# Two-layer transformer with three attention groups and a squared-ReLU feed-forward block

A Trainium2 kernel in Tile, and a series of changes to it. Each change is traced through the code, then its result is given.

Each layer is a list of weight units; `sp` loads a unit into a `raw` tile, `act` and `dve` split it into `hi` and `lo` halves, and PE multiplies these with split activations into `acc` and `att` banks of PSUM. The main loop gives every unit one slot with the steps PE work, "pre", "mid", "post", evacuation and "ext", and `at` hangs the norms, rotary embeddings and attention heads on these steps. Under `tc.manual_schedule()` each engine's instructions stand in the order of the code, and the build adds the semaphores between engines. Every SBUF tile takes a slot of its tag at its first write, and a slot is handed on only when all accesses to its old tile are done. The residual stream stays in the eight `xt` tiles, which are normalised and stored at the end.

## The inputs

The reference program's inputs, by name, type and shape:

~~~text
x: float32 [1, 256, 2048]
ln1_g: float32 [2, 2048]
w_in: float32 [2, 2048, 4608]
g_q_a: float32 [2, 448]
w_uq: float32 [2, 448, 768]
g_kv_a: float32 [2, 512]
w_ukv: float32 [2, 512, 1024]
g_qn_b: float32 [2, 128]
g_kn_b: float32 [2, 128]
g_out: float32 [2, 2048]
w_out: float32 [2, 2048, 2048]
ln2_g: float32 [2, 2048]
w_ff1: float32 [2, 2048, 8192]
w_ff2: float32 [2, 8192, 2048]
ln_f_g: float32 [2048]
~~~

## The kernel

This version passes the check below.

~~~python
import math
from collections import defaultdict
from contextlib import ExitStack
import concourse.bass as bass
import concourse.tile as tile
from concourse import mybir
from concourse.masks import make_identity
from concourse._compat import with_exitstack
F32 = mybir.dt.float32
F32R = mybir.dt.float32r
AF = mybir.ActivationFunctionType
ALU = mybir.AluOpType
AX = mybir.AxisListType
PSUM = bass.MemoryType.PSUM
P = 128
T = 256
D = 2048
KT = 16
DEPTH = 2
EPS = 1e-6
NG = 58
HL_BUFS = 5
RAW_BUFS = 3
WARM = 12
def split_chunks(n):
    return [n] if n <= 1024 else [n // 2, n // 2]
GROUP = {"s": 0, "a": 0, "b": 0, "u": 1, "v": 0, "c": 0, "o": 2, "p": 2, "w": 2, "f": 3, "g": 4}
NGROUP = 5
def layer_units():
    names = [f"s{c}" for c in range(4)] + [f"a{m}" for m in range(4, 8)]
    names += ["b0", "b1", "un", "b2", "b3", "ur", "b4", "b5", "uk", "b6", "b7", "uv"]
    names += [f"v{k}" for k in range(8)]
    names += [f"c{m}" for m in range(12)]
    names += [f"o{m}" for m in range(8)]
    names += [f"p{m}" for m in range(8, 16)]
    names += [f"w{j}" for j in range(4)]
    for q in range(4):
        names += [f"f{16 * q + m}" for m in range(16)]
        names += [f"g{16 * q + m}" for m in range(16)]
    cols = {"ur": 1024, "o": 1280, "w": 1536}
    return [(n, cols.get(n, cols.get(n[0], 2048))) for n in names]
UNITS = layer_units()
POS = {n: i for i, (n, _) in enumerate(UNITS)}
X2_ORDER = list(range(8, 16)) + list(range(8))
@with_exitstack
def kernel_body(
    ctx: ExitStack,
    tc: tile.TileContext,
    xin: bass.AP,
    ws: list,
    gains: bass.AP,
    tabs: bass.AP,
    out: bass.AP,
):
    nc = tc.nc
    pe, act, dve, pool, sp = nc.tensor, nc.scalar, nc.vector, nc.gpsimd, nc.sync
    ctx.enter_context(tc.manual_schedule())
    const = ctx.enter_context(tc.tile_pool(name="const", bufs=1))
    sb = ctx.enter_context(tc.tile_pool(name="sb", bufs=1))
    ps = ctx.enter_context(tc.tile_pool(name="ps", bufs=1, space=PSUM))
    uid = [0]
    def nm(s):
        uid[0] += 1
        return f"{s}_{uid[0]}"
    def ring(dt=F32):
        return sb.tile([P, 512], dt, tag="ring", name=nm("ring"), bufs=24)
    def hxt():
        return sb.tile([P, 512], F32R, tag="hx", name=nm("hx"), bufs=16)
    def t1k():
        return sb.tile([P, T], F32, tag="t", name=nm("t"), bufs=9)
    def z2():
        return sb.tile([P, 512], F32, tag="z2", name=nm("z2"), bufs=4)
    def stat(n):
        return sb.tile([P, n], F32, tag=f"st{n}", name=nm("st"), bufs=8)
    def accbank():
        return ps.tile([P, 512], F32, tag="acc", name=nm("acc"), bufs=4)
    def attbank():
        return ps.tile([P, 512], F32, tag="att", name=nm("att"), bufs=3)
    units = [(l,) + u for l in range(DEPTH) for u in UNITS]
    chunks = []
    unit_chunks = []
    off = defaultdict(int)
    unit_src = []
    for u, (l, name, n) in enumerate(units):
        ids = []
        g = l * NGROUP + GROUP[name[0]]
        unit_src.append((g, off[g], n))
        off[g] += P * n
        o = 0
        for c in split_chunks(n):
            ids.append(len(chunks))
            chunks.append((u, o, c))
            o += c
        unit_chunks.append(ids)
    raw_t, hi_t, lo_t = {}, {}, {}
    loaded = [0]
    splitted = [0]
    def load_part(u, c0, c1):
        g, o, n = unit_src[u]
        if c0 == 0:
            raw_t[u] = sb.tile([P, 2048], F32, tag="raw", name=nm("raw"), bufs=RAW_BUFS)
        src = ws[g][o:o + P * n].rearrange("(p n) -> p n", n=n)
        sp.dma_start(out=raw_t[u][:, c0:c1], in_=src[:, c0:c1])
    def load_to(u):
        while loaded[0] < min(u, len(units)):
            load_part(loaded[0], 0, unit_src[loaded[0]][2])
            loaded[0] += 1
    def split_to(c):
        while splitted[0] < min(c, len(chunks)):
            k = splitted[0]
            u, o, n = chunks[k]
            load_to(u + 1)
            t = raw_t[u][:, o:o + n]
            hi = sb.tile([P, 1024], F32R, tag="hi", name=nm("hi"), bufs=HL_BUFS)
            lo = sb.tile([P, 1024], F32R, tag="lo", name=nm("lo"), bufs=HL_BUFS)
            act.activation(out=hi[:, :n], in_=t, func=AF.Copy)
            dve.tensor_tensor(out=lo[:, :n], in0=t, in1=hi[:, :n].bitcast(F32), op=ALU.subtract)
            hi_t[k], lo_t[k] = hi, lo
            splitted[0] += 1
            if k == unit_chunks[u][-1]:
                load_to(u + 1 + RAW_BUFS)
    ones = const.tile([P, P], F32, name="ones")
    pool.memset(ones, 1.0)
    small = ps.tile([P, 512], F32, name="small")
    for _ in range(WARM):
        pe.matmul(small[:, :P], ones, ones, start=True, stop=True)
    g_sb = const.tile([P, 2 * NG + 16], F32, name="g_sb")
    act.dma_start(out=g_sb, in_=gains)
    xt = [const.tile([P, 2 * T], F32, name=f"xt{g}") for g in range(8)]
    for g in range(8):
        sp.dma_start(out=xt[g], in_=xin[g])
        if g < 4:
            load_part(g // 2, (g % 2) * 1024, (g % 2 + 1) * 1024)
            loaded[0] = g // 2 + 1
        elif g == 4:
            load_to(RAW_BUFS)
    ident = const.tile([P, P], F32, name="ident")
    make_identity(nc, ident)
    nhalf = const.tile([P, 16], F32, name="nhalf")
    pool.memset(nhalf, -0.5)
    def xs(m):
        return xt[m // 2][:, (m % 2) * T:(m % 2 + 1) * T]
    def gcol(l, base, k):
        c = l * NG + base + k
        return g_sb[:, c:c + 1]
    G_LN1, G_LN2, G_OUT, G_QA, G_KVA, G_QN, G_KN = 0, 16, 32, 48, 52, 56, 57
    def scaled_split(dst, src, g):
        act.activation(out=dst[:, :T], in_=src, func=AF.Copy, scale=g)
        dve.scalar_tensor_tensor(out=dst[:, T:], in0=src, scalar=g, in1=dst[:, :T].bitcast(F32),
                                 op0=ALU.mult, op1=ALU.subtract)
    def new_acc():
        return sb.tile([P, T], F32, tag="sacc", name=nm("sacc"), bufs=3)
    def add_sq(acc, src, first, n=P):
        if first:
            pool.tensor_tensor(out=acc[:n], in0=src, in1=src, op=ALU.mult)
            return
        s = sb.tile([P, 512], F32, tag="sq", name=nm("sq"), bufs=2)
        pool.tensor_tensor(out=s[:n, :T], in0=src, in1=src, op=ALU.mult)
        pool.tensor_tensor(out=acc[:n], in0=acc[:n], in1=s[:n, :T], op=ALU.add)
    nsum = [0]
    def sums_tile():
        nsum[0] += 1
        c = 16 * (nsum[0] % 8)
        return small[:, c:c + 16]
    def token_sums(b, col, src):
        for tb in range(2):
            pe.matmul(b[:, col + tb:col + tb + 1], src[:, tb * P:(tb + 1) * P], ones[:, 0:1],
                      start=True, stop=True)
    def rsqrt_mean(sums, n, w):
        ms = stat(w)
        r = stat(w)
        dve.tensor_scalar(out=ms, in0=sums, scalar1=1.0 / n, scalar2=EPS, op0=ALU.mult, op1=ALU.add)
        pool.tensor_tensor(out=r, in0=ms, in1=nhalf[:, :w], op=ALU.pow)
        return r
    def bcast_diag(r):
        d = t1k()
        for i in range(2):
            dve.tensor_scalar(out=d[:, i * P:(i + 1) * P], in0=ident, scalar1=r[:, i:i + 1], scalar2=None,
                              op0=ALU.mult)
        return d
    def bcast_mm(d, b=None):
        if b is None:
            b = small[:, T:]
        for i in range(2):
            pe.matmul(b[:, i * P:(i + 1) * P], ones, d[:, i * P:(i + 1) * P], start=True, stop=True)
        return b
    def bcast_copy(b):
        t = rb_tile()
        act.activation(out=t, in_=b, func=AF.Copy)
        return t
    def rb_tile():
        return sb.tile([P, T], F32, tag="rb", name=nm("rb"), bufs=3)
    def zevac(acc, dst):
        t = t1k()
        act.activation(out=t, in_=acc[:, T:], func=AF.Copy)
        dve.tensor_tensor(out=dst, in0=acc[:, :T], in1=t, op=ALU.add)
    def resid3(acc, m):
        t = t1k()
        act.activation(out=t, in_=acc[:, T:], func=AF.Copy)
        dve.tensor_tensor(out=xs(m), in0=acc[:, :T], in1=xs(m), op=ALU.add)
        pool.tensor_tensor(out=xs(m), in0=xs(m), in1=t, op=ALU.add)
    def resid(acc, m):
        dve.tensor_tensor(out=xs(m), in0=acc[:, :T], in1=xs(m), op=ALU.add)
        dve.tensor_tensor(out=xs(m), in0=acc[:, T:], in1=xs(m), op=ALU.add)
    sched = defaultdict(list)
    nslots = len(units)
    per_layer = nslots // DEPTH
    slot_pe = {}
    slot_ev = {}
    def wtile(i, t, w=P):
        ids = unit_chunks[i]
        per = chunks[ids[0]][2] // w
        c = ids[t // per]
        o = (t % per) * w
        return hi_t[c][:, o:o + w], lo_t[c][:, o:o + w]
    def mm_tile(i, t0, srcs, acc):
        n = len(srcs)
        for k in range(n):
            h, lo = wtile(i, t0 + k)
            s = srcs[k]
            pe.matmul(acc, h, s, start=k == 0, stop=False)
            pe.matmul(acc[:, T:], lo, s[:, :T], start=False, stop=k == n - 1)
    def layer(l):
        base = l * per_layer
        st = layer_state[l]
        def at(name, pos, f, d=0):
            i = POS[name] if isinstance(name, str) else name
            sched[base + i + d, pos].append(f)
        def define(name, f, e):
            slot_pe[base + POS[name]], slot_ev[base + POS[name]] = f, e
        hx = st["hx"]
        def load_tables():
            st["ta"] = ring()
            act.dma_start(out=st["ta"], in_=tabs[0])
            st["tb"] = ring()
            act.dma_start(out=st["tb"], in_=tabs[1])
        def gain_tables():
            for k, gi in (("tbq", G_QN), ("tbk", G_KN)):
                t = ring()
                dve.tensor_scalar(out=t, in0=st["tb"], scalar1=gcol(l, gi, 0), scalar2=None, op0=ALU.mult)
                st[k] = t
        def rope32(z, tab):
            zc = z.rearrange("p (a t) -> p a t", t=T)
            t2 = z2()
            c = tab[:, 0:T].unsqueeze(1).to_broadcast([P, 2, T])
            s_ = tab[:, T:2 * T].unsqueeze(1).to_broadcast([P, 2, T])
            v2 = t2.rearrange("p (a t) -> p a t", t=T)
            for eng, d, s in ((dve, 96, 64), (pool, 0, 32), (pool, 32, 0), (pool, 64, 96)):
                eng.tensor_tensor(out=v2[d:d + 32], in0=zc[s:s + 32], in1=s_[s:s + 32], op=ALU.mult)
            pool.tensor_tensor(out=zc, in0=zc, in1=c, op=ALU.mult)
            return z, t2
        def rope_add(t1, t2):
            dve.tensor_tensor(out=t1, in0=t1, in1=t2, op=ALU.add)
            return t1
        def split_tile(z, eng):
            hi, lo = ring(F32R), ring(F32R)
            act.activation(out=hi, in_=z, func=AF.Copy)
            eng.tensor_tensor(out=lo, in0=z, in1=hi.bitcast(F32), op=ALU.subtract)
            return hi, lo
        def gemm_acc(name, t0, srcs, acc=None):
            if acc is None:
                acc = accbank()
            mm_tile(base + POS[name], t0, srcs, acc)
            return acc
        at("s1", "post", load_tables)
        at("s3", "post", gain_tables)
        def a_ev(m, acc):
            st["z", m] = t1k()
            zevac(acc, st["z", m])
        def a_hi(m):
            z = st["z", m]
            d = ring(F32R)
            st.setdefault("cq" if m < 4 else "ckv", []).append(d)
            g = gcol(l, G_QA, m) if m < 4 else gcol(l, G_KVA, m - 4)
            act.activation(out=d[:, :T], in_=z, func=AF.Copy, scale=g)
        def a_lo(m):
            z = st["z", m]
            d = st["cq"][m] if m < 4 else st["ckv"][m - 4]
            g = gcol(l, G_QA, m) if m < 4 else gcol(l, G_KVA, m - 4)
            dve.scalar_tensor_tensor(out=d[:, T:], in0=z, scalar=g, in1=d[:, :T].bitcast(F32),
                                     op0=ALU.mult, op1=ALU.subtract)
            if m == 3:
                st["kr"] = sb.tile([P, T], F32, tag="kr", name=nm("kr"), bufs=1)
                dve.tensor_copy(out=st["kr"][64:128], in_=z[64:128])
        def a_sq(m):
            z = st["z", m]
            if m % 4 == 0:
                st["accq" if m < 4 else "acckv"] = new_acc()
            if m == 3:
                add_sq(st["accq"], z[0:64], False, 64)
            else:
                add_sq(st["accq" if m < 4 else "acckv"], z, m % 4 == 0)
        for m in range(8):
            for f in (a_hi, a_lo, a_sq):
                at("s3" if m < 4 else f"a{m}", "post", lambda f=f, m=m: f(m), 1)
        def mk_s(c):
            def f():
                if c == 0:
                    st["accs"] = [accbank() for _ in range(4)]
                for k in range(4):
                    s = hx[4 * c + k]
                    for m in range(4):
                        h, lo = wtile(base + POS[f"s{c}"], 4 * k + m)
                        a = st["accs"][m]
                        pe.matmul(a, h, s, start=c + k == 0, stop=False)
                        pe.matmul(a[:, T:], lo, s[:, :T], start=False, stop=c + k == 6)
            def e():
                if c == 3:
                    for m in range(4):
                        a_ev(m, st["accs"][m])
            define(f"s{c}", f, e)
        def mk_a(m):
            def f():
                st["acc"] = gemm_acc(f"a{m}", 0, hx, attbank() if m < 6 else None)
            define(f"a{m}", f, lambda: a_ev(m, st["acc"]))
        for m in range(4):
            mk_s(m)
            mk_a(4 + m)
        def sums(key, *srcs):
            def f():
                b = st["sum_" + key] = sums_tile()
                for i, s in enumerate(srcs):
                    token_sums(b, 2 * i, s())
            return f
        def diag(key):
            def f():
                st["diag"] = bcast_diag(st[key])
            return f
        def bmm():
            st["bc"] = bcast_mm(st["diag"])
        def bcp(key):
            def f():
                st[key] = bcast_copy(st["bc"])
            return f
        def r1_fin():
            r1 = st["r1"] = rsqrt_mean(st["sum_x"][:, 0:2], D, 2)
            st["r1sq"], st["r1h"] = stat(2), stat(2)
            dve.tensor_tensor(out=st["r1sq"], in0=r1, in1=r1, op=ALU.mult)
            dve.tensor_scalar(out=st["r1h"], in0=r1, scalar1=1.0 / math.sqrt(128), scalar2=None, op0=ALU.mult)
        at("a6", "ext", sums("x", lambda: st["accx"]))
        at("a7", "pre", r1_fin)
        at("a7", "post", diag("r1"))
        at("a7", "ext", bmm)
        at("b0", "pre", bcp("r1b"))
        def kpe():
            z, ta = st["kr"], st["ta"]
            k = ring(F32R)
            t1, t2 = t1k(), t1k()
            pool.tensor_tensor(out=t1[64:128], in0=z[64:128], in1=ta[64:128, 0:T], op=ALU.mult)
            dve.tensor_tensor(out=t2[64:96], in0=z[96:128], in1=ta[96:128, T:], op=ALU.mult)
            dve.tensor_tensor(out=t2[96:128], in0=z[64:96], in1=ta[64:96, T:], op=ALU.mult)
            dve.tensor_tensor(out=t1[64:128], in0=t1[64:128], in1=t2[64:128], op=ALU.add)
            dve.tensor_tensor(out=t1[64:128], in0=t1[64:128], in1=st["r1b"][64:128], op=ALU.mult)
            dve.tensor_copy(out=t1[0:64], in_=t1[64:128])
            act.activation(out=k[:, :T], in_=t1, func=AF.Copy)
            dve.tensor_tensor(out=k[:, T:], in0=t1, in1=k[:, :T].bitcast(F32), op=ALU.subtract)
            st["kpe"] = k
        at("b0", "post", kpe)
        def rq_fin():
            b = st["sum_q"]
            t, r = stat(4), stat(4)
            dve.scalar_tensor_tensor(out=t[:, 0:2], in0=b[:, 0:2], scalar=1.0 / 448, in1=st["r1sq"],
                                     op0=ALU.mult, op1=ALU.mult)
            dve.scalar_tensor_tensor(out=t[:, 2:4], in0=b[:, 2:4], scalar=1.0 / 512, in1=st["r1sq"],
                                     op0=ALU.mult, op1=ALU.mult)
            dve.tensor_scalar(out=t, in0=t, scalar1=EPS, scalar2=None, op0=ALU.add)
            pool.tensor_tensor(out=r, in0=t, in1=nhalf[:, :4], op=ALU.pow)
            st["rq_r"] = r
        def rq_fin2():
            r = st["rq_r"]
            st["rqh"], st["rkv"] = stat(2), stat(2)
            dve.scalar_tensor_tensor(out=st["rqh"], in0=r[:, 0:2], scalar=1.0 / math.sqrt(192), in1=st["r1"],
                                     op0=ALU.mult, op1=ALU.mult)
            dve.tensor_tensor(out=st["rkv"], in0=r[:, 2:4], in1=st["r1"], op=ALU.mult)
        at("b0", "ext", sums("q", lambda: st["accq"], lambda: st["acckv"]))
        at("b1", "pre", rq_fin)
        at("b1", "post", rq_fin2)
        at("b1", "post", diag("rkv"))
        at("b1", "ext", bmm)
        at("un", "pre", bcp("rkvb"))
        def mk_b(m):
            def f():
                st["acc"] = gemm_acc(f"b{m}", 0, hx)
            def e():
                if m == 0:
                    st["bq"] = []
                    st["ssb"] = stat(16)
                if m % 2 == 0:
                    st["zb"] = z2()
                zevac(st["acc"], st["zb"][:, (m % 2) * T:(m % 2 + 1) * T])
            define(f"b{m}", f, e)
        for m in range(8):
            mk_b(m)
        def b_sq():
            s = st["sqb"] = sb.tile([P, 512], F32, tag="sq", name=nm("sq"), bufs=2)
            pool.tensor_tensor(out=s, in0=st["zb"], in1=st["zb"], op=ALU.mult)
        def b_rope(p):
            st["br", p] = rope32(st["zb"], st["tbq"] if p < 3 else st["tbk"])
        def b_rope2(p):
            z = rope_add(*st["br", p])
            if p < 3:
                st["bq"].append(split_tile(z, pool))
            else:
                st["zk"] = z
        def b_sum_copy(p):
            dve.tensor_copy(out=st["ssb"][:, 4 * p:4 * p + 4], in_=st["sum_b"][:, 0:4])
        for p, name in enumerate(("un", "ur", "uk", "uv")):
            at(name, "pre", b_sq)
            at(name, "mid", lambda p=p: b_rope(p))
            at(name, "pre", lambda p=p: b_rope2(p), 2)
            at(name, "ext", sums("b", lambda: st["sqb"], lambda: st["sqb"][:, T:]))
            at(name, "pre", lambda p=p: b_sum_copy(p), 1)
        def rb_fin():
            ssv = st["ssb"].rearrange("p (h t) -> p h t", t=2)
            t, r = stat(16), stat(16)
            tv = t.rearrange("p (h t) -> p h t", t=2)
            r1sq = st["r1sq"].unsqueeze(1).to_broadcast([P, 8, 2])
            dve.scalar_tensor_tensor(out=tv, in0=ssv, scalar=1.0 / 128, in1=r1sq, op0=ALU.mult, op1=ALU.mult)
            dve.tensor_scalar(out=t, in0=t, scalar1=EPS, scalar2=None, op0=ALU.add)
            pool.tensor_tensor(out=r, in0=t, in1=nhalf[:, :16], op=ALU.pow)
            st["rb_r"] = r
        def rb_fin2():
            rv = st["rb_r"].rearrange("p (h t) -> p h t", t=2)
            r1 = st["r1"].unsqueeze(1)
            rs = st["rbh"] = stat(16)
            rsv = rs.rearrange("p (h t) -> p h t", t=2)
            dve.scalar_tensor_tensor(out=rsv[:, 0:6], in0=rv[:, 0:6], scalar=1.0 / math.sqrt(128),
                                     in1=r1.to_broadcast([P, 6, 2]), op0=ALU.mult, op1=ALU.mult)
            dve.tensor_tensor(out=rsv[:, 6:8], in0=rv[:, 6:8], in1=r1.to_broadcast([P, 2, 2]), op=ALU.mult)
            st["rk0"], st["rk1"] = rs[:, 12:14], rs[:, 14:16]
        def kb_diag():
            st["kd"] = [bcast_diag(st["rk0"]), bcast_diag(st["rk1"])]
        def kb_mm():
            b = st["kb"] = attbank()
            for j in range(2):
                bcast_mm(st["kd"][j], b[:, j * T:(j + 1) * T])
        def kb_scale():
            dve.tensor_tensor(out=st["zk"], in0=st["kb"], in1=st["zk"], op=ALU.mult)
            st["bq"].append(split_tile(st["zk"], dve))
        at("v0", "pre", rb_fin)
        at("v1", "post", rb_fin2)
        at("v1", "post", kb_diag)
        at("v1", "ext", kb_mm)
        at("v2", "pre", kb_scale)
        def un_pe():
            st["accs"] = [gemm_acc("un", 4 * h, st["cq"]) for h in range(4)]
        def un_ev(j):
            d = st["zq", j] = sb.tile([P, 512], F32, tag="pp", name=nm("zq"), bufs=5)
            for k in range(2):
                zevac(st["accs"][2 * j + k], d[:, k * T:(k + 1) * T])
        def un_split(j):
            st.setdefault("qn", []).append(split_tile(st["zq", j], pool))
        def ur_pe():
            st["accs"] = [gemm_acc("ur", 4 * j, st["cq"]) for j in range(2)]
        def ur_ev():
            st["zr"] = z2()
            for k in range(2):
                zevac(st["accs"][k], st["zr"][:, k * T:(k + 1) * T])
        def ur_rope():
            st["qrr"] = rope32(st["zr"], st["ta"])
        def ur_rope2():
            st["qr"] = split_tile(rope_add(*st["qrr"]), dve)
        def uk_pe():
            st["accs"] = [gemm_acc("uk", 4 * h, st["ckv"]) for h in range(4)]
        def uk_ev(j):
            d = st["zq", j] = sb.tile([P, 512], F32, tag="pp", name=nm("zq"), bufs=5)
            for k in range(2):
                s = d[:, k * T:(k + 1) * T]
                zevac(st["accs"][2 * j + k], s)
                pool.tensor_tensor(out=s, in0=s, in1=st["rkvb"], op=ALU.mult)
        def uk_split(j):
            st.setdefault("kn", []).append(split_tile(st["zq", j], pool))
        def v_mm(name, srcs, k0, kt):
            for k in range(4):
                h, lo = wtile(base + POS[name], k, 512)
                s = srcs[k0 + k]
                first, last = k0 + k == 0, k0 + k == kt - 1
                for tb in range(2):
                    a = st["accv"][tb]
                    sh = s[:, tb * P:(tb + 1) * P]
                    sl = s[:, T + tb * P:T + (tb + 1) * P]
                    pe.matmul(a, sh, h, start=first, stop=False)
                    pe.matmul(a, sh, lo, start=False, stop=False)
                    pe.matmul(a, sl, h, start=False, stop=last)
        def v_ev(scale):
            vs = [(ring(F32R), ring(F32R)) for _ in range(2)]
            for tb in range(2):
                act.activation(out=vs[tb][0], in_=st["accv"][tb], func=AF.Copy, scale=scale[:, tb:tb + 1])
            for tb in range(2):
                dve.scalar_tensor_tensor(out=vs[tb][1], in0=st["accv"][tb], scalar=scale[:, tb:tb + 1],
                                         in1=vs[tb][0].bitcast(F32), op0=ALU.mult, op1=ALU.subtract)
            return vs
        def uv_pe():
            st["accv"] = [accbank(), accbank()]
            v_mm("uv", st["ckv"], 0, 4)
        def uv_ev():
            st["va"] = v_ev(st["rkv"])
        define("un", un_pe, lambda: un_ev(1))
        at("un", "post", lambda: un_ev(0))
        for j in range(2):
            at("b2", "mid", lambda j=j: un_split(j))
            at("b6", "mid", lambda j=j: uk_split(j))
        define("ur", ur_pe, ur_ev)
        define("uk", uk_pe, lambda: uk_ev(1))
        at("uk", "post", lambda: uk_ev(0))
        define("uv", uv_pe, uv_ev)
        at("b5", "mid", ur_rope)
        at("b6", "pre", ur_rope2)
        def mk_v(k):
            def f():
                if k % 4 == 0:
                    st["accv"] = [accbank(), accbank()]
                v_mm(f"v{k}", hx, (k % 4) * 4, 16)
            def e():
                if k % 4 == 3:
                    st.setdefault("v", []).append(v_ev(st["r1"]))
            define(f"v{k}", f, e)
        for k in range(8):
            mk_v(k)
        def c_tables():
            src = ring()
            act.dma_start(out=src, in_=tabs[2])
            st["tc"] = src
            st["mask"] = ring()
            act.dma_start(out=st["mask"], in_=tabs[3])
        def c_tables2():
            st["cc"], st["sc"] = ring(), ring()
            for t, o in ((st["cc"], 0), (st["sc"], T)):
                src = st["tc"][:, o:o + T]
                dve.tensor_copy(out=t[:, :T], in_=src)
                dve.tensor_tensor(out=t[:, T:], in0=src, in1=st["r1b"], op=ALU.mult)
        at("uv", "post", c_tables)
        at("v2", "post", c_tables2)
        def mk_c(m):
            def f():
                st["acc"] = gemm_acc(f"c{m}", 0, hx)
            def e():
                if m == 0:
                    st["cqk"] = []
                if m % 2 == 0:
                    st["zc"] = z2()
                zevac(st["acc"], st["zc"][:, (m % 2) * T:(m % 2 + 1) * T])
            define(f"c{m}", f, e)
        def c_rope():
            z = st["zc"]
            t2 = z2()
            for eng, d, s in ((dve, 0, 64), (pool, 64, 0)):
                eng.tensor_tensor(out=t2[d:d + 64], in0=z[s:s + 64], in1=st["sc"][s:s + 64], op=ALU.mult)
            pool.tensor_tensor(out=z, in0=z, in1=st["cc"], op=ALU.mult)
            st["crr"] = z, t2
        def c_rope2():
            st["crr"] = rope_add(*st["crr"])
        def c_rope3():
            st["cqk"].append(split_tile(st["crr"], pool))
        for m in range(12):
            mk_c(m)
        for h in range(6):
            at(POS["c0"] + 2 * h + 2, "pre", c_rope)
            at(POS["c0"] + 2 * h + 2, "mid", c_rope2)
            at(POS["c0"] + 2 * h + 2, "post", c_rope3)
        def mm3(o, a, b, asl, bsl, start, stop):
            pe.matmul(o, a[0][asl], b[0][bsl], start=start, stop=False)
            pe.matmul(o, a[0][asl], b[1][bsl], start=False, stop=False)
            pe.matmul(o, a[1][asl], b[0][bsl], start=False, stop=stop)
        def s_mm(g, h, hs):
            b = hs["s"] = attbank()
            every = slice(None)
            for tb in range(2):
                o = b[:, tb * T:(tb + 1) * T]
                def cols(c0, n=P):
                    return slice(c0, c0 + n)
                if g == "A":
                    c0 = (h % 2) * T
                    r = slice((h % 2) * 64, (h % 2) * 64 + 64)
                    kp = st["kpe"]
                    mm3(o, st["qn"][h // 2], st["kn"][h // 2], (every, cols(c0 + tb * P)), (every, cols(c0, T)),
                        True, False)
                    mm3(o, st["qr"], (kp[:, :T], kp[:, T:]), (r, cols((h // 2) * T + tb * P)), (r, cols(0, T)),
                        False, True)
                elif g == "B":
                    mm3(o, st["bq"][h // 2], st["bq"][3], (every, cols((h % 2) * T + tb * P)),
                        (every, cols((h // 3) * T, T)), True, True)
                else:
                    mm3(o, st["cqk"][h], st["cqk"][h], (every, cols(tb * P)), (every, cols(T, T)), True, True)
        def s_max(g, h, hs):
            p = hs["p"] = sb.tile([P, 512], F32, tag="pp", name=nm("p"), bufs=5)
            b = hs["s"]
            mx, nb = stat(2), stat(2)
            pv, bv = p.rearrange("p (a t) -> p a t", t=T), b.rearrange("p (a t) -> p a t", t=T)
            if g == "C":
                for tb in range(2):
                    dve.scalar_tensor_tensor(out=pv[:, tb], in0=bv[:, tb], scalar=st["r1h"][:, tb:tb + 1],
                                             in1=st["mask"][:, tb * T:(tb + 1) * T], op0=ALU.mult, op1=ALU.add)
                dve.tensor_reduce(out=mx, in_=pv, axis=AX.X, op=ALU.max)
                dve.tensor_scalar(out=nb, in0=mx, scalar1=-1.0, scalar2=None, op0=ALU.mult)
                hs["sc"], hs["src"] = None, p
            else:
                sc = st["rqh"] if g == "A" else st["rbh"][:, 2 * h:2 * h + 2]
                dve.tensor_reduce(out=mx, in_=bv, axis=AX.X, op=ALU.max)
                dve.scalar_tensor_tensor(out=nb, in0=mx, scalar=-1.0, in1=sc, op0=ALU.mult, op1=ALU.mult)
                hs["sc"], hs["src"] = sc, b
            hs["nb"] = nb
        def s_exp(hs):
            den = hs["den"] = stat(2)
            sc = hs["sc"]
            for tb in range(2):
                act.activation(out=hs["p"][:, tb * T:(tb + 1) * T], in_=hs["src"][:, tb * T:(tb + 1) * T],
                               func=AF.Exp, bias=hs["nb"][:, tb:tb + 1],
                               scale=1.0 if sc is None else sc[:, tb:tb + 1], accum_out=den[:, tb:tb + 1])
        def s_norm(hs):
            rec = stat(2)
            dve.reciprocal(out=rec, in_=hs["den"])
            for tb in range(2):
                o = hs["p"][:, tb * T:(tb + 1) * T]
                dve.tensor_scalar(out=o, in0=o, scalar1=rec[:, tb:tb + 1], scalar2=None, op0=ALU.mult)
        def transp(hs):
            b = hs["tb"] = attbank()
            p = hs["p"]
            for kb in range(2):
                for tb in range(2):
                    pe.transpose(b[:, kb * T + tb * P:kb * T + (tb + 1) * P],
                                 p[:, tb * T + kb * P:tb * T + (kb + 1) * P], ident)
        def t_copy(hs):
            hi, lo = hs["pt"] = [sb.tile([P, 512], F32R, tag="pp", name=nm("pt"), bufs=5) for _ in range(2)]
            act.activation(out=hi, in_=hs["tb"], func=AF.Copy)
            dve.tensor_tensor(out=lo, in0=hs["tb"], in1=hi.bitcast(F32), op=ALU.subtract)
        def pv_mm(g, h, hs):
            b = hs["pv"] = attbank()
            every = slice(None)
            for kb in range(2):
                if g == "A":
                    v, c = st["va"][kb], h
                elif g == "B":
                    v, c = st["v"][0][kb], h // 3
                else:
                    v, c = st["v"][(2 + h) // 4][kb], (2 + h) % 4
                mm3(b[:, :T], v, hs["pt"], (every, slice(c * P, (c + 1) * P)), (every, slice(kb * T, (kb + 1) * T)),
                    kb == 0, kb == 1)
        def o_ev(g, h, hs):
            o = sb.tile([P, T], F32, tag="o", name=nm("o"), bufs=6)
            act.activation(out=o, in_=hs["pv"][:, :T], func=AF.Copy)
            if h == 0:
                st["o" + g] = []
                st["acc" + g] = new_acc()
            add_sq(st["acc" + g], o, h == 0)
            st["o" + g].append(o)
        heads = [("A", h, POS["b7"] + h) for h in range(4)]
        heads += [("B", h, POS["v2"] + h) for h in range(6)]
        heads += [("C", h, POS["c3"] + 2 * h) for h in range(6)]
        for (g, h, s) in heads:
            hs = {}
            at(s + 2, "ext", lambda g=g, h=h, hs=hs: pv_mm(g, h, hs))
            at(s + 1, "ext", lambda hs=hs: transp(hs))
            at(s, "ext", lambda g=g, h=h, hs=hs: s_mm(g, h, hs))
            at(s + 3, "pre", lambda g=g, h=h, hs=hs: o_ev(g, h, hs))
            at(s + 2, "pre", lambda hs=hs: t_copy(hs))
            at(s + 1, "pre", lambda g=g, h=h, hs=hs: s_max(g, h, hs))
            at(s + 1, "mid", lambda hs=hs: s_exp(hs))
            at(s + 1, "mid", lambda hs=hs: s_norm(hs))
        def grp_fin(g, n):
            st["r" + g] = rsqrt_mean(st["sum_" + g][:, 0:2], n, 2)
        def grp_mix(g, h, kt):
            o = st["o" + g][h]
            dve.scalar_tensor_tensor(out=o, in0=o, scalar=gcol(l, G_OUT, kt), in1=st["rb" + g], op0=ALU.mult,
                                     op1=ALU.mult)
            d = ring(F32R)
            act.activation(out=d[:, :T], in_=o, func=AF.Copy)
            pool.tensor_tensor(out=d[:, T:], in0=o, in1=d[:, :T].bitcast(F32), op=ALU.subtract)
            st.setdefault("mixed", {})[kt] = d
        for (g, name, n, k0, per) in (("A", "v4", 4, 0, 2), ("B", "c2", 6, 4, 2), ("C", "o4", 6, 10, 3)):
            s = POS[name]
            at(s, "ext", sums(g, lambda g=g: st["acc" + g]))
            at(s + 1, "pre", lambda g=g, n=n: grp_fin(g, n * P))
            at(s + 1, "post", diag("r" + g))
            at(s + 1, "ext", bmm)
            at(s + 2, "pre", bcp("rb" + g))
            for h in range(n):
                at(s + 2 + h // per, "post", lambda g=g, h=h, kt=k0 + h: grp_mix(g, h, kt))
        def x_hi(m, nst, gbase, nl):
            if gbase is None:
                return
            d = hxt()
            act.activation(out=d[:, :T], in_=xs(m), func=AF.Copy, scale=gcol(nl, gbase, m))
            nst["hx"].append(d)
        def x_lo(m, nst, gbase, nl):
            if gbase is None:
                return
            d = nst["hx"][m if gbase == G_LN1 else X2_ORDER.index(m)]
            dve.scalar_tensor_tensor(out=d[:, T:], in0=xs(m), scalar=gcol(nl, gbase, m),
                                     in1=d[:, :T].bitcast(F32), op0=ALU.mult, op1=ALU.subtract)
        def x_sq(m, first, nst, gbase):
            if first:
                nst["accx"] = new_acc()
            s = nst["accx"] if first else sb.tile([P, 512], F32, tag="sq", name=nm("sq"), bufs=2)
            act.activation(out=s[:, :T], in_=xs(m), func=AF.Square)
            if not first:
                pool.tensor_tensor(out=nst["accx"], in0=nst["accx"], in1=s[:, :T], op=ALU.add)
            if gbase is None:
                c = DEPTH * NG + m
                dve.tensor_scalar(out=xs(m), in0=xs(m), scalar1=g_sb[:, c:c + 1], scalar2=None, op0=ALU.mult)
        def next_x(name, ms, first, nst, gbase, nl):
            if name is None:
                for m in ms:
                    x_hi(m, nst, gbase, nl)
                for m in ms:
                    x_lo(m, nst, gbase, nl)
                for m in ms:
                    x_sq(m, False, nst, gbase)
                return
            for m in ms:
                at(name, "post", lambda m=m: x_hi(m, nst, gbase, nl), 1)
                at(name, "post", lambda m=m: x_lo(m, nst, gbase, nl), 1)
                at(name, "post", lambda m=m: x_sq(m, first, nst, gbase), 1)
        st2 = {"hx": []}
        def mk_o(m):
            def f():
                st["acc"] = gemm_acc(f"o{m}", 0, [st["mixed"][k] for k in range(10)])
            define(f"o{m}", f, lambda: resid(st["acc"], m))
        def mk_p(m):
            def f():
                st["acc"] = gemm_acc(f"p{m}", 0, [st["mixed"][k] for k in range(16)])
            define(f"p{m}", f, lambda: resid3(st["acc"], m))
            next_x(f"p{m}", [m], m == 8, st2, G_LN2, l)
        def mk_w(j):
            def f():
                st["accs"] = [gemm_acc(f"w{j}", 6 * k, [st["mixed"][10 + c] for c in range(6)]) for k in range(2)]
            def e():
                for k in range(2):
                    (resid if j == 3 else resid3)(st["accs"][k], 2 * j + k)
                if j == 3:
                    next_x(None, [6, 7], False, st2, G_LN2, l)
            define(f"w{j}", f, e)
            if j < 3:
                next_x(f"w{j}", [2 * j, 2 * j + 1], False, st2, G_LN2, l)
        for m in range(8):
            mk_o(m)
        for m in range(8, 16):
            mk_p(m)
        for j in range(4):
            mk_w(j)
        def mk_f(i):
            m = i % 16
            def f():
                st2["acc", m] = gemm_acc(f"f{i}", 0, st2["hx"])
            def ev():
                acc = st2.pop(("acc", m))
                if m == 0:
                    st2["u"] = []
                z = t1k()
                zevac(acc, z)
                dve.scalar_tensor_tensor(out=z, in0=z, scalar=0.0, in1=st2["r2b"], op0=ALU.max, op1=ALU.mult)
                d = ring(F32R)
                act.activation(out=d[:, :T], in_=z, func=AF.Square)
                pool.tensor_tensor(out=z, in0=z, in1=z, op=ALU.mult)
                dve.tensor_tensor(out=d[:, T:], in0=z, in1=d[:, :T].bitcast(F32), op=ALU.subtract)
                st2["u"].append(d)
            if i < 2:
                define(f"f{i}", f, lambda: None)
                at("f2", "post", ev)
            else:
                define(f"f{i}", f, ev)
        def r2_sum():
            st2["sum"] = sums_tile()
            token_sums(st2["sum"], 0, st2["accx"])
        def r2_fin():
            st["r2"] = rsqrt_mean(st2["sum"][:, 0:2], D, 2)
        def r2_cp():
            st2["r2b"] = bcast_copy(st["bc"])
        at("f0", "ext", r2_sum)
        at("f1", "pre", r2_fin)
        at("f1", "post", diag("r2"))
        at("f1", "ext", bmm)
        at("f2", "pre", r2_cp)
        def mk_g(i):
            q, m = divmod(i, 16)
            def f():
                st["acc"] = gemm_acc(f"g{i}", 0, st2["u"])
            nxt = (layer_state[l + 1], G_LN1, l + 1) if l + 1 < DEPTH else (final_state, None, None)
            def e():
                resid(st["acc"], m)
                if i == 63:
                    next_x(None, [m], False, *nxt)
            define(f"g{i}", f, e)
            if 48 <= i < 63:
                next_x(f"g{i}", [m], m == 0, *nxt)
        for i in range(64):
            mk_f(i)
            mk_g(i)
    layer_state = [{"hx": []} for _ in range(DEPTH)]
    final_state = {}
    for l in range(DEPTH):
        layer(l)
    st0 = layer_state[0]
    st0["accx"] = new_acc()
    for m in range(KT):
        d = hxt()
        scaled_split(d, xs(m), gcol(0, G_LN1, m))
        st0["hx"].append(d)
        add_sq(st0["accx"], xs(m), m == 0)
        if m % 2:
            split_to(min((m + 1) // 2, HL_BUFS))
    def run(i, pos):
        for f in sched.pop((i, pos), ()):
            f()
    for i in range(nslots):
        slot_pe[i]()
        run(i, "pre")
        target = unit_chunks[i][0] + HL_BUFS
        if i + 1 < nslots:
            target = max(target, unit_chunks[i + 1][-1] + 1)
        split_to(min(target, splitted[0] + 1))
        run(i, "mid")
        split_to(target)
        run(i, "post")
        slot_ev[i]()
        run(i, "ext")
    assert not sched
    b = sums_tile()
    token_sums(b, 0, final_state["accx"])
    r = rsqrt_mean(b[:, 0:2], D, 2)
    rfb = bcast_copy(bcast_mm(bcast_diag(r)))
    for j in (6, 0, 1, 2, 7, 3, 4, 5):
        vv = xt[j].rearrange("p (a t) -> p a t", t=T)
        eng = pool if j >= 6 else dve
        eng.tensor_tensor(out=vv, in0=vv, in1=rfb.unsqueeze(1).to_broadcast([P, 2, T]), op=ALU.mult)
        q = act if j % 2 else sp
        q.dma_start(out=out[j], in_=xt[j])
def _tables():
    import numpy as np
    def inv(dim):
        e = -np.arange(0, dim, 2, dtype=np.float32) / np.float32(dim)
        return np.power(10000.0, e.astype(np.float64)).astype(np.float32)
    pos = np.arange(T, dtype=np.float32)
    row = np.repeat(np.arange(T // 64, dtype=np.float32), 64)
    col = np.tile(np.arange(64, dtype=np.float32), T // 64)
    p = np.arange(P)
    def cs(ang, second):
        a = ang.astype(np.float64)
        s = np.sin(a)
        s[second] = -s[second]
        return np.concatenate([np.cos(a), s], axis=1).astype(np.float32)
    i64 = inv(64)[p % 32][:, None]
    ta = cs(i64 * pos[None, :], p % 64 >= 32)
    tb = cs(i64 * np.where((p < 64)[:, None], row[None, :], col[None, :]).astype(np.float32), p % 64 >= 32)
    tcc = cs(inv(128)[p % 64][:, None] * pos[None, :], p >= 64)
    i = np.arange(T)[:, None]
    j = np.arange(T)[None, :]
    d = j - i
    cnt = np.zeros((T, T))
    for w, dil in ((128, 1), (512, 4), (2048, 16)):
        cnt += (d % dil == 0) & (np.abs(d) // dil <= w // (2 * dil))
    mk = np.where(cnt > 0, np.log(np.maximum(cnt, 1)), -1e30).astype(np.float32)
    mk = np.concatenate([mk[:P], mk[P:]], axis=1)
    return np.ascontiguousarray(np.stack([ta, tb, tcc, mk]))
def _weights(inp):
    import numpy as np
    parts = [[] for _ in range(DEPTH * NGROUP)]
    def mcols(w, starts, kt):
        blk = [w[:, s:s + P].reshape(kt, P, P).transpose(1, 0, 2).reshape(P, kt * P) for s in starts]
        return np.concatenate(blk, axis=1)
    def put_in(g, a):
        parts[g].append(np.ascontiguousarray(a).reshape(-1))
    for l in range(DEPTH):
        win, wuq, wukv = inp["w_in"][l], inp["w_uq"][l], inp["w_ukv"][l]
        wo, f1, f2 = inp["w_out"][l], inp["w_ff1"][l], inp["w_ff2"][l]
        first = np.concatenate([win[:, :448], win[:, 960:1024]], axis=1)
        b_cols = [1024 + P * i for i in range(6)] + [1792, 1920]
        c_cols = [s for h in range(6) for s in (2304 + P * h, 3072 + P * h)]
        vcat = np.concatenate([win[:, 2048:2304], win[:, 3840:4608]], axis=1)
        uq = np.concatenate([wuq, np.zeros((64, wuq.shape[1]), wuq.dtype)], axis=0)
        uqr = np.concatenate([uq[:, h * 192 + 128:h * 192 + 192] for h in range(4)], axis=1)
        uv = np.concatenate([wukv[:, h * 256 + 128:h * 256 + 256] for h in range(4)], axis=1)
        f1p = f1.reshape(KT, P, -1)[X2_ORDER].reshape(D, -1)
        for name, n in UNITS:
            kind = name[0]
            i = int(name[1:]) if kind != "u" else 0
            def put(a, g=l * NGROUP + GROUP[kind]):
                put_in(g, a)
            if kind == "s":
                put(first[i * 512:(i + 1) * 512].reshape(4, P, 512).transpose(1, 0, 2).reshape(P, 2048))
            elif kind == "a":
                put(mcols(win, [448 + P * (i - 4)], 16))
            elif kind == "b":
                put(mcols(win, [b_cols[i]], 16))
            elif kind == "c":
                put(mcols(win, [c_cols[i]], 16))
            elif name == "un":
                put(mcols(uq, [h * 192 for h in range(4)], 4))
            elif name == "ur":
                put(mcols(uqr, [0, P], 4))
            elif name == "uk":
                put(mcols(wukv, [h * 256 for h in range(4)], 4))
            elif name == "uv":
                put(uv.reshape(4, P, 512).transpose(1, 0, 2).reshape(P, 2048))
            elif kind == "v":
                blk = vcat[(i % 4) * 512:(i % 4 + 1) * 512, (i // 4) * 512:(i // 4 + 1) * 512]
                put(blk.reshape(4, P, 512).transpose(1, 0, 2).reshape(P, 2048))
            elif kind == "o":
                put(mcols(wo[:1280], [P * i], 10))
            elif kind == "p":
                put(mcols(wo, [P * i], 16))
            elif kind == "w":
                put(mcols(wo[1280:], [2 * P * i, 2 * P * i + P], 6))
            elif kind == "f":
                put(mcols(f1p, [P * i], 16))
            elif kind == "g":
                q, m = divmod(i, 16)
                put(mcols(f2[q * D:(q + 1) * D], [P * m], 16))
    return [np.concatenate(p) for p in parts]
def _gains(inp):
    import numpy as np
    cols = []
    for l in range(DEPTH):
        cols += [inp["ln1_g"][l].reshape(16, P).T, inp["ln2_g"][l].reshape(16, P).T,
                 inp["g_out"][l].reshape(16, P).T]
        qa = inp["g_q_a"][l]
        cols.append(np.concatenate([qa, np.zeros(64, qa.dtype)]).reshape(4, P).T)
        cols.append(inp["g_kv_a"][l].reshape(4, P).T)
        cols += [inp["g_qn_b"][l].reshape(P, 1), inp["g_kn_b"][l].reshape(P, 1)]
    cols.append(inp["ln_f_g"].reshape(16, P).T)
    return np.ascontiguousarray(np.concatenate(cols, axis=1))
def kernel(**inputs):
    import numpy as np
    import concourse.bacc as bacc
    from concourse.bass_utils import run_bass_kernel_spmd
    inp = {k: np.asarray(v) for k, v in inputs.items()}
    x = inp["x"][0]
    arrays = {
        "xin": np.ascontiguousarray(x.T.reshape(8, 2, P, T).transpose(0, 2, 1, 3).reshape(8, P, 2 * T)),
        "gains": _gains(inp),
        "tabs": _tables(),
    }
    for i, w in enumerate(_weights(inp)):
        arrays[f"w{i}"] = w
    nc = bacc.Bacc("TRN2", target_bir_lowering=False, num_devices=1)
    a = {n: nc.dram_tensor(f"in_{n}_dram", v.shape, mybir.dt.from_np(v.dtype), kind="ExternalInput").ap()
         for n, v in arrays.items()}
    o = nc.dram_tensor("out_0_dram", (8, P, 2 * T), F32, kind="ExternalOutput").ap()
    ws = [a[f"w{i}"] for i in range(DEPTH * NGROUP)]
    with tile.TileContext(nc) as tc:
        kernel_body(tc, a["xin"], ws, a["gains"], a["tabs"], o)
    r = run_bass_kernel_spmd(nc, [{f"in_{n}_dram": v for n, v in arrays.items()}], core_ids=[0])
    o = r.results[0]["out_0_dram"].reshape(8, P, 2, T).transpose(3, 0, 2, 1).reshape(1, T, D)
    return np.ascontiguousarray(o)
~~~

## The check

Each version is built for the chip and then run in the instruction-level simulator with its race detector on. The run must end, and the outputs must be finite and agree with the reference within bounds. A version can fail by a data race (a PSUM bank conflict among them), a semaphore race, a deadlock, NaN or inf, wrong values, a read of memory that it has not written, or a refusal by the build. The simulator fills memory that was never written with NaN and refuses most reads of bytes that still belong to an earlier tile. Tile gives a tile its slot at its first write; tiles of one tag take their slots in the order in which the code first writes them, while other ready work may be reordered; a deadlock over slots is found when the kernel is built.

## Change 1, to the kernel above

~~~diff
--- before.py
+++ after.py
@@ -63,7 +63,7 @@
         uid[0] += 1
         return f"{s}_{uid[0]}"
     def ring(dt=F32):
-        return sb.tile([P, 512], dt, tag="ring", name=nm("ring"), bufs=24)
+        return sb.tile([P, 512], dt, tag="ring", name=nm("ring"), bufs=25)
     def hxt():
         return sb.tile([P, 512], F32R, tag="hx", name=nm("hx"), bufs=16)
     def t1k():
@@ -178,9 +178,8 @@
             dve.tensor_scalar(out=d[:, i * P:(i + 1) * P], in0=ident, scalar1=r[:, i:i + 1], scalar2=None,
                               op0=ALU.mult)
         return d
-    def bcast_mm(d, b=None):
-        if b is None:
-            b = small[:, T:]
+    def bcast_mm(d):
+        b = small[:, T:]
         for i in range(2):
             pe.matmul(b[:, i * P:(i + 1) * P], ones, d[:, i * P:(i + 1) * P], start=True, stop=True)
         return b
@@ -428,20 +427,20 @@
                                      in1=r1.to_broadcast([P, 6, 2]), op0=ALU.mult, op1=ALU.mult)
             dve.tensor_tensor(out=rsv[:, 6:8], in0=rv[:, 6:8], in1=r1.to_broadcast([P, 2, 2]), op=ALU.mult)
             st["rk0"], st["rk1"] = rs[:, 12:14], rs[:, 14:16]
-        def kb_diag():
-            st["kd"] = [bcast_diag(st["rk0"]), bcast_diag(st["rk1"])]
-        def kb_mm():
-            b = st["kb"] = attbank()
-            for j in range(2):
-                bcast_mm(st["kd"][j], b[:, j * T:(j + 1) * T])
-        def kb_scale():
-            dve.tensor_tensor(out=st["zk"], in0=st["kb"], in1=st["zk"], op=ALU.mult)
-            st["bq"].append(split_tile(st["zk"], dve))
+        def kb_scale(j):
+            def f():
+                b = bcast_copy(st["bc"])
+                k = st["zk"][:, j * T:(j + 1) * T]
+                dve.tensor_tensor(out=k, in0=k, in1=b, op=ALU.mult)
+                if j == 1:
+                    st["bq"].append(split_tile(st["zk"], dve))
+            return f
         at("v0", "pre", rb_fin)
-        at("v1", "post", rb_fin2)
-        at("v1", "post", kb_diag)
-        at("v1", "ext", kb_mm)
-        at("v2", "pre", kb_scale)
+        at("v0", "post", rb_fin2)
+        for j in range(2):
+            at(f"v{j}", "post", diag(f"rk{j}"))
+            at(f"v{j}", "ext", bmm)
+            at(f"v{j + 1}", "pre", kb_scale(j))
         def un_pe():
             st["accs"] = [gemm_acc("un", 4 * h, st["cq"]) for h in range(4)]
         def un_ev(j):
@@ -551,7 +550,7 @@
         def c_rope2():
             st["crr"] = rope_add(*st["crr"])
         def c_rope3():
-            st["cqk"].append(split_tile(st["crr"], pool))
+            st["cqk"].append(split_tile(st["crr"], dve))
         for m in range(12):
             mk_c(m)
         for h in range(6):
@@ -667,7 +666,7 @@
             act.activation(out=d[:, :T], in_=o, func=AF.Copy)
             pool.tensor_tensor(out=d[:, T:], in0=o, in1=d[:, :T].bitcast(F32), op=ALU.subtract)
             st.setdefault("mixed", {})[kt] = d
-        for (g, name, n, k0, per) in (("A", "v4", 4, 0, 2), ("B", "c2", 6, 4, 2), ("C", "o4", 6, 10, 3)):
+        for (g, name, n, k0, per) in (("A", "v4", 4, 0, 2), ("B", "c2", 6, 4, 2), ("C", "o3", 6, 10, 2)):
             s = POS[name]
             at(s, "ext", sums(g, lambda g=g: st["acc" + g]))
             at(s + 1, "pre", lambda g=g, n=n: grp_fin(g, n * P))
~~~

The change broadcasts `rk0` and `rk1` through `small` and `bcast_copy` in two steps, moves group C's normalisation from `o4` to `o3`, runs `c_rope3`'s subtraction on `dve`, and gives `ring` 25 slots. Two things are to be checked: whether each half of `zk` is scaled from `st["bc"]` before the next `bmm` overwrites it, and whether `accC` holds all six heads when `sums` reads it.

`bmm` at `v0` "ext" fills `small[:, T:]` from `diag("rk0")`, and `kb_scale(0)` copies it out at `v1` "pre", after `b_rope2(3)` in the same list has set `zk`. The second `bmm` stands at `v1` "ext" and its copy at `v2` "pre". Each half of `zk` gets its own factor.

Group C's heads still start at `POS["c3"] + 2 * h`, so head 5 starts at `o1` and its `o_ev` adds to `accC` at `o4` "pre". `sums` reads `accC` at `o3` "ext" with five heads in it. That is a fault of values, and it could show only once the kernel runs.

Allocation of `sb` comes earlier, in the build. `ring` takes 25 × 2 KiB = 50 KiB; `hx` 32, `raw` 24, `hi` and `lo` 40, `pp` 10, `t` 9, `z2` 8, `o` 6, `sq` 4, and `sacc`, `rb`, `kr` 7 bring it to 190 KiB, and the `stat` tags add at least 704 B. The Trainium skill's SBUF page gives about 208 KiB usable; `const` holds 18,000 B and leaves 190.4 KiB. The pool does not fit.

Verdict: the build refuses it.

Result: the version was refused by the build.

~~~text
ValueError: Not enough space for pool "sb" with 191 kb per partition, max_allocated=0 in MemoryType.SB. There was 190.25 kb per partition left
  Pool allocated at kernel.py:59
  line 940, in kernel: kernel_body(tc, a["xin"], ws, a["gains"], a["tabs"], o)
~~~

## Change 2, to the kernel above

~~~diff
--- before.py
+++ after.py
@@ -63,7 +63,7 @@
         uid[0] += 1
         return f"{s}_{uid[0]}"
     def ring(dt=F32):
-        return sb.tile([P, 512], dt, tag="ring", name=nm("ring"), bufs=24)
+        return sb.tile([P, 512], dt, tag="ring", name=nm("ring"), bufs=20)
     def hxt():
         return sb.tile([P, 512], F32R, tag="hx", name=nm("hx"), bufs=16)
     def t1k():
@@ -178,9 +178,8 @@
             dve.tensor_scalar(out=d[:, i * P:(i + 1) * P], in0=ident, scalar1=r[:, i:i + 1], scalar2=None,
                               op0=ALU.mult)
         return d
-    def bcast_mm(d, b=None):
-        if b is None:
-            b = small[:, T:]
+    def bcast_mm(d):
+        b = small[:, T:]
         for i in range(2):
             pe.matmul(b[:, i * P:(i + 1) * P], ones, d[:, i * P:(i + 1) * P], start=True, stop=True)
         return b
@@ -428,20 +427,20 @@
                                      in1=r1.to_broadcast([P, 6, 2]), op0=ALU.mult, op1=ALU.mult)
             dve.tensor_tensor(out=rsv[:, 6:8], in0=rv[:, 6:8], in1=r1.to_broadcast([P, 2, 2]), op=ALU.mult)
             st["rk0"], st["rk1"] = rs[:, 12:14], rs[:, 14:16]
-        def kb_diag():
-            st["kd"] = [bcast_diag(st["rk0"]), bcast_diag(st["rk1"])]
-        def kb_mm():
-            b = st["kb"] = attbank()
-            for j in range(2):
-                bcast_mm(st["kd"][j], b[:, j * T:(j + 1) * T])
-        def kb_scale():
-            dve.tensor_tensor(out=st["zk"], in0=st["kb"], in1=st["zk"], op=ALU.mult)
-            st["bq"].append(split_tile(st["zk"], dve))
+        def kb_scale(j):
+            def f():
+                b = bcast_copy(st["bc"])
+                k = st["zk"][:, j * T:(j + 1) * T]
+                dve.tensor_tensor(out=k, in0=k, in1=b, op=ALU.mult)
+                if j == 1:
+                    st["bq"].append(split_tile(st["zk"], dve))
+            return f
         at("v0", "pre", rb_fin)
-        at("v1", "post", rb_fin2)
-        at("v1", "post", kb_diag)
-        at("v1", "ext", kb_mm)
-        at("v2", "pre", kb_scale)
+        at("v0", "post", rb_fin2)
+        for j in range(2):
+            at(f"v{j}", "post", diag(f"rk{j}"))
+            at(f"v{j}", "ext", bmm)
+            at(f"v{j + 1}", "pre", kb_scale(j))
         def un_pe():
             st["accs"] = [gemm_acc("un", 4 * h, st["cq"]) for h in range(4)]
         def un_ev(j):
@@ -551,7 +550,7 @@
         def c_rope2():
             st["crr"] = rope_add(*st["crr"])
         def c_rope3():
-            st["cqk"].append(split_tile(st["crr"], pool))
+            st["cqk"].append(split_tile(st["crr"], dve))
         for m in range(12):
             mk_c(m)
         for h in range(6):
@@ -646,7 +645,7 @@
             st["o" + g].append(o)
         heads = [("A", h, POS["b7"] + h) for h in range(4)]
         heads += [("B", h, POS["v2"] + h) for h in range(6)]
-        heads += [("C", h, POS["c3"] + 2 * h) for h in range(6)]
+        heads += [("C", h, POS["c2"] + 2 * h) for h in range(6)]
         for (g, h, s) in heads:
             hs = {}
             at(s + 2, "ext", lambda g=g, h=h, hs=hs: pv_mm(g, h, hs))
@@ -667,7 +666,7 @@
             act.activation(out=d[:, :T], in_=o, func=AF.Copy)
             pool.tensor_tensor(out=d[:, T:], in0=o, in1=d[:, :T].bitcast(F32), op=ALU.subtract)
             st.setdefault("mixed", {})[kt] = d
-        for (g, name, n, k0, per) in (("A", "v4", 4, 0, 2), ("B", "c2", 6, 4, 2), ("C", "o4", 6, 10, 3)):
+        for (g, name, n, k0, per) in (("A", "v4", 4, 0, 2), ("B", "c2", 6, 4, 2), ("C", "o3", 6, 10, 2)):
             s = POS[name]
             at(s, "ext", sums(g, lambda g=g: st["acc" + g]))
             at(s + 1, "pre", lambda g=g, n=n: grp_fin(g, n * P))
~~~

The change broadcasts `rk0` and `rk1` in two steps through `small`, starts group C's heads and normalisation one slot earlier, moves `c_rope3`'s subtraction to `dve`, and cuts `ring` to 20 slots. Two things are to be checked: whether every `ring` tile finds a slot whose release does not depend on that tile, and whether `accC` holds all six heads when `sums` reads it.

In code order, 20 `ring` tiles are live after `uk_split` at `b6`: `tbk`, four `ckv`, `kpe`, four `qn`, four `bq`, two `qr`, four `kn`. `b_rope2(2)` at `b7` wants two more. `uv_pe` frees `ckv[0]` and `ckv[1]` with k = 0 and 1, which use only its first weight chunk, split at `b6`.

At `uv` evacuation 19 are live and `v_ev` writes four. `s_mm` of head A1 at `uv` "ext" frees `qn[0]` and `kn[0]`, four tiles, without reading `va`. At `c6` "post" 19 are live: `v` 8, `mixed` 8, `cc`, `sc`, `mask`. `cqk[2]` and two `mixed` tiles need four slots. The "ext" list has `pv_mm` of head C1 before `s_mm` of head C2, so PE frees the four tiles of `v[0]` without `cqk[2]`. Elsewhere the count stays within 20; no wait closes a circle.

Head C5 starts at `POS["c2"] + 10`, which is `o0`, and its `o_ev` runs at `o3` "pre". `sums` stands at `o3` "ext", and its matmuls wait for `pool`'s fifth and last addition, that of head C5, so `accC` is complete.

Verdict: it passes the check.

Result: the version passed the check.

## Change 3, on top of change 2

This one passes the check and is taken as given; later changes start from it.

~~~diff
--- before.py
+++ after.py
@@ -63,7 +63,7 @@
         uid[0] += 1
         return f"{s}_{uid[0]}"
     def ring(dt=F32):
-        return sb.tile([P, 512], dt, tag="ring", name=nm("ring"), bufs=20)
+        return sb.tile([P, 512], dt, tag="ring", name=nm("ring"), bufs=24)
     def hxt():
         return sb.tile([P, 512], F32R, tag="hx", name=nm("hx"), bufs=16)
     def t1k():
~~~

## Change 4, on top of change 3

~~~diff
--- before.py
+++ after.py
@@ -462,7 +462,7 @@
         def uk_pe():
             st["accs"] = [gemm_acc("uk", 4 * h, st["ckv"]) for h in range(4)]
         def uk_ev(j):
-            d = st["zq", j] = sb.tile([P, 512], F32, tag="pp", name=nm("zq"), bufs=5)
+            d = st["zq", j] = z2()
             for k in range(2):
                 s = d[:, k * T:(k + 1) * T]
                 zevac(st["accs"][2 * j + k], s)
~~~

The change takes the two tiles that `uk_ev` fills from the four-slot `z2` tag in place of the five-slot `pp` tag. Two things are to be checked: whether `uk_ev` can get both `z2` slots while `zr`, `zb` and the `rope32` temporaries await `ur_rope2` and `b_rope2`, and whether `uk_split` reads both tiles before a later `z2` tile takes their slots.

Four `z2` tiles are taken before `uk_ev` runs: `zr` at the evacuation of `ur`, `zb` at `b4`, the `t2` of `ur_rope` at `b5` "mid", and the `t2` of `b_rope(2)` at `uk` "mid". That is 4 of 4. `uk_ev(0)` at `uk` "post" needs a fifth, first written by the `dve.tensor_tensor` in `zevac`.

`zr` and its `t2` are freed by `ur_rope2` at `b6` "pre", and `zb` and its `t2` by `b_rope2(2)` at `b7` "pre". Both begin with `rope_add`, a `dve` instruction that stands later in the code. `tc.manual_schedule()` keeps that order, and the Trainium skill's PSUM page calls VectorE's queue strict FIFO. So the `zevac` add waits for a slot, the slot waits for `rope_add`, and `rope_add` waits behind the `zevac` add.

The stall spreads. The four `acc` banks of `uk` stay full, so `b6` gets none, and the `lo` subtractions that would free a `raw` tile queue on `dve` as well. `uk_split` at `b6` "mid" never finds its input written, so the second place is not reached.

Verdict: it deadlocks.

Result: the version deadlocked.

~~~text
DeadlockException: Deadlock detected!
Tile z2_236_1179 (needed by I-1182, InstTensorTensor from kernel.py::195) is waiting for a slot of tag 'z2' of pool 'sb' (bufs=4); all of that tag's slots are held by z2_207_1015, z2_213_1064, z2_221_1112, z2_233_1169.
Tile acc_242_1201 (needed by I-1202, InstMatmult from kernel.py::220) is waiting for a slot of tag 'acc' of pool 'ps' (bufs=4); all of that tag's slots are held by acc_225_1125, acc_226_1134, acc_227_1143, acc_228_1152.
Tile raw_247_1244 (needed by I-1245, InstDMACopy from kernel.py::103) is waiting for a slot of tag 'raw' of pool 'sb' (bufs=3); all of that tag's slots are held by raw_206_1013, raw_220_1110, raw_232_1167.
If the tiles on a line above must be live at the same time, raise bufs= for their tag or give some of them another tag.
[cut]
~~~

## Change 5, on top of change 3

~~~diff
--- before.py
+++ after.py
@@ -444,7 +444,7 @@
         def un_pe():
             st["accs"] = [gemm_acc("un", 4 * h, st["cq"]) for h in range(4)]
         def un_ev(j):
-            d = st["zq", j] = sb.tile([P, 512], F32, tag="pp", name=nm("zq"), bufs=5)
+            d = st["zq", j] = z2()
             for k in range(2):
                 zevac(st["accs"][2 * j + k], d[:, k * T:(k + 1) * T])
         def un_split(j):
~~~

The change takes the two tiles that `un_ev` fills from the four-slot `z2` tag in place of the five-slot `pp` tag. Two things are to be checked: whether `un_split` releases both tiles without waiting on the `zb` that `b2` writes next, and whether both `un_ev` tiles find `z2` slots while `zb` and its `rope32` temporary stay live until `b_rope2`.

`un_split` stands at `b2` "mid" for both tiles. In `split_tile`, `act` copies to `hi` and `pool` subtracts into `lo`; both read tiles whose `zevac` adds ran at `un` "post" and at the evacuation of `un`. The four `ring` tiles written raise the live count from 12 to 16 of 24. The next `zb` is first written at the evacuation of `b2`, after "mid" in the code, and nothing ahead of the splits on `act` or `pool` reads it. Both tiles are released without it.

For the slots, `zb` is taken at the evacuation of `b0`, its `rope32` temporary at `un` "mid", and the two `un_ev` tiles at `un` "post" and at its evacuation: 4 of 4. `zb` and the temporary stay until `b_rope2(0)` at `b3` "pre". The only request in between is the `zb` of `b2`, and it takes a slot that `un_split` has freed.

From `ur` on the `un_ev` tiles are gone: `zb`, its temporary, `zr` and the `zb` of `b4` make four. Every wait is for earlier code.

Verdict: it passes the check.

Result: the version passed the check.
